# A change to a kernel

A Trainium2 kernel in Tile. Each change is traced through the code before it is run; then its result is given, and at the end why.

## The inputs

From the reference program:

~~~python
D_MODEL = 1024
BATCH = 1
SEQ = 512
DEPTH = 1
D_CONV = D_MODEL // 2
CONV_WIDTH = 31
M_INNER = D_MODEL // 2
M_HEADS = 4
M_HEAD_DIM = M_INNER // M_HEADS
QK_CONV_WIDTH = 4
CHUNK = 64
N_GROUPS = 4
E_PER_GROUP = 8
N_EXPERTS = N_GROUPS * E_PER_GROUP
TOP_K = 2
D_EXPERT = D_MODEL // 2
EXPERT_ROWS = 128
RMS_EPS = 1e-6
LN_EPS = 1e-5
IN_WIDTHS = (D_CONV, D_CONV, M_INNER, M_INNER, M_INNER, M_INNER, M_HEADS, M_HEADS, D_MODEL, D_MODEL)
D_IN = 2 * D_CONV + 4 * M_INNER + 2 * M_HEADS + 2 * D_MODEL
DEPTH_2 = 2
N_A_LAYERS = DEPTH_2 // 2
N_B_LAYERS = DEPTH_2 - N_A_LAYERS
A_HEADS = 8
A_DK = 128
A_DV = 128
A_CONV = 4
A_CHUNK = 64
A_QK = A_HEADS * A_DK
A_V = A_HEADS * A_DV
A_IN = 2 * A_QK + 2 * A_V + 2 * A_HEADS
B_HEADS = 16
B_KV_HEADS = 4
B_GROUP = B_HEADS // B_KV_HEADS
B_DH = 64
B_WINDOW = 128
B_BLOCK = 128
FFN_DIM = 2816
FFN_CONV = 3
EPS = 1e-6
_drawn_inputs = setup_inputs
def setup_inputs(seed=0):
    out = dict(first_inputs(seed))
    for name, value in second_inputs(seed + 1).items():
        if name != "x":
            out[name + "_2"] = value
    return out
def setup_inputs(seed=0):
    import zlib
    import numpy as np
    out = dict(_drawn_inputs(seed))
    spreads = {}
    factors = {'g_norm1': 6.671,
     'conv_dw_b': 5.256,
     'conv_ln_g': 8.0,
     'conv_ln_b': 6.669,
     'qk_conv_b': 7.338,
     'm_norm_g': 8.0,
     'g_norm2': 3.239,
     'b_rg': 8.0,
     'b_re': 8.0,
     'kv_norm_2': 3.631,
     'kv_b_2': 3.668,
     'b_norm_2': 6.147,
     'b_b_q_2': 8.0,
     'b_b_o_2': 9.834,
     'f_conv_b_2': 2.992,
     'b_sinks_2': 7.7}
    for name, (base, spread) in spreads.items():
        noise = np.random.default_rng([zlib.crc32(name.encode()), seed]).standard_normal(out[name].shape)
        drawn = base * np.exp(spread * noise) if base else spread * noise
        out[name] = __import__('jax').numpy.asarray(drawn.astype(out[name].dtype))
    for name, factor in factors.items():
        out[name] = (out[name] * factor).astype(out[name].dtype)
    return out
~~~

## The kernel

This version passes the check below. Parts that the changes do not touch are left out, as marked.

~~~python
from contextlib import ExitStack
import numpy as np
import concourse.bass as bass
import concourse.tile as tile
from concourse import mybir
from concourse.masks import make_identity
F32 = mybir.dt.float32
F32R = mybir.dt.float32r
I32 = mybir.dt.int32
U8 = mybir.dt.uint8
ACTF = mybir.ActivationFunctionType
ALU = mybir.AluOpType
AX = mybir.AxisListType
PSUM = bass.MemoryType.PSUM
DRAM = bass.MemoryType.DRAM
T = 512
NT = 4
D = 1024
KD = 8
EPS = 1e-6
WAITS = (24, 13)
class Net:
    def __init__(self, ctx, tc, a):
        self.ctx, self.tc, self.nc, self.a = ctx, tc, tc.nc, a
        self.pools = {}
        self.n = 0
        self.later = []
# ... lines 28 to 31 left out
        self.pools[name] = p
        return p
    def tl(self, pool, tag, shape, dt=F32, bufs=None):
        self.n += 1
        kw = {} if bufs is None else {"bufs": bufs}
        return self.pools[pool].tile(shape, dt, tag=tag, name=f"{tag}_{self.n}", **kw)
    def act(self, dt=F32, shape=(128, T)):
        return self.tl("act", "act", list(shape), dt)
    def small(self, shape, dt=F32, tag="small"):
        n = 1
        for x in shape[1:]:
            n *= x
        if n >= 24:
            return self.act(dt, shape)
        return self.tl("small", f"{tag}{shape[1:]}{dt}", list(shape), dt)
    def const(self, name, shape, dt=F32):
        return self.pools["cst"].tile(list(shape), dt, name=name, tag=name)
# ... lines 49 to 56 left out
        self.ident = self.const("ident", [128, 128])
# ... lines 58 to 65 left out
        nc.scalar.copy(out=self.pick, in_=z)
# ... lines 67 to 70 left out
    def wk_ps(self):
        return self.tl("ps", "wk", [128, T], F32, bufs=self.n_wk)
# ... lines 73 to 83 left out
        self.nc.scalar.copy(out=hi, in_=src)
        self.nc.vector.tensor_tensor(out=lo, in0=src, in1=hi.bitcast(F32), op=ALU.subtract)
    def split_act(self, src, scale=None):
# ... lines 87 to 95 left out
        for _ in self.dense_steps(p, w, x, first, last, off):
# ... lines 97 to 100 left out
        mm = self.nc.tensor.matmul
# ... lines 102 to 114 left out
        for _ in self.rsqrt_steps(y, x, n, scale, eps):
# ... lines 116 to 138 left out
    def colsums(self, p, src, first=True, last=True, c0=0):
        for i in range(NT):
            self.nc.tensor.matmul(out=p[:, c0 + i:c0 + i + 1], lhsT=src[:, i * 128:(i + 1) * 128], rhs=self.ones,
                                  start=first and i == 0, stop=last and i == NT - 1)
    def sumsq(self, p, hs, gain=None, c0=0, first=True, last=True, direct=False):
        nc = self.nc
        acc = None
        for k, h in enumerate(hs):
            sq = self.act()
# ... lines 148 to 150 left out
            elif k == 0:
                acc = sq
# ... lines 153 to 166 left out
        self.nc.scalar.copy(out=rb, in_=pb)
# ... lines 168 to 173 left out
    def rms_later(self, hs, gain, done, waits, eps=EPS):
# ... lines 175 to 177 left out
        acc, x = None, []
        for k, h in enumerate(hs):
            x.append(self.split_act(h, gain[:, k:k + 1]))
            sq = self.act()
            nc.scalar.activation(out=sq, in_=h, func=ACTF.Square)
            if acc is None:
                acc = sq
# ... lines 185 to 202 left out
        self.later = [(0, part(total, j, i)) for j in range(2) for i in range(NT)] + [(0, part(row, i)) for i in range(NT)]
        self.later[0] = waits[0], self.later[0][1]
        self.later[8] = waits[1], self.later[8][1]
        return x
    def tick(self):
        if self.later:
            n, f = self.later[0]
            if n:
                self.later[0] = n - 1, f
            else:
                self.later.pop(0)
                f()
# ... lines 215 to 225 left out
        mm = self.nc.tensor.matmul
        mm(out=p[:2 * n], lhsT=wc[:, k], rhs=x[0], start=k == 0, stop=False)
        mm(out=p[:n], lhsT=wc[:, k, :n], rhs=x[1], start=False, stop=k == KD - 1)
# ... lines 229 to 231 left out
        nc.scalar.copy(out=t[:2 * n], in_=p[:2 * n])
# ... lines 233 to 251 left out
    def ffn(self, hs, gain, w_up, taps, bias, w_down):
# ... lines 253 to 255 left out
        for half in range(2):
            av, ps = [], []
# ... lines 258 to 308 left out
class Delta:
# ... lines 310 to 332 left out
    def rows(self, name, p, n):
# ... lines 334 to 336 left out
        nc.scalar.copy(out=t[0:n], in_=p[0:n])
# ... lines 338 to 346 left out
    def delta(self, combine, first, gf, w_head, taps, dtB, alogB, onorm, w_out):
        nc = self.nc
        mm = nc.tensor.matmul
# ... lines 350 to 360 left out
        x2, x = combine(use, norms)
# ... lines 362 to 369 left out
        on = []
# ... lines 371 to 409 left out
    def dl_decays(self, p, r, dtB, alogB):
        nc = self.nc
        mm = nc.tensor.matmul
# ... lines 413 to 430 left out
        pg = self.wk_ps()
        g2 = g.rearrange("p n h -> p (n h)")
        mm(out=pg[:, 0:32], lhsT=self.tri, rhs=g2, start=True, stop=True)
        mm(out=pg[:, 32:64], lhsT=self.ones.to_broadcast([128, 128]), rhs=g2, start=True, stop=True)
# ... lines 435 to 438 left out
        pr = self.wk_ps()
# ... lines 440 to 448 left out
    def softplus(self, x, shape):
# ... lines 450 to 460 left out
        acc = n()
        nc.vector.tensor_scalar(out=acc, in0=z2, scalar1=1.0 / 17, scalar2=None, op0=ALU.mult)
        for c in (15, 13, 11, 9, 7, 5, 3):
            b = n()
            nc.vector.scalar_tensor_tensor(out=b, in0=acc, scalar=1.0 / c, in1=z2, op0=ALU.add, op1=ALU.mult)
            acc = b
# ... lines 467 to 517 left out
    def dl_pre(self, s, h):
        nc = self.nc
        mm = nc.tensor.matmul
# ... lines 521 to 561 left out
        qd, ke = self.act(), eg
# ... lines 563 to 587 left out
    def dl_blocks(self, s):
        nc = self.nc
        mm = nc.tensor.matmul
# ... lines 591 to 603 left out
        mm(out=pN[:, :w], lhsT=self.blk, rhs=M[:, :w], start=True, stop=True)
        nc.scalar.copy(out=M[:, w:], in_=pN[:, :w])
# ... lines 606 to 609 left out
        for j in range(B - 1):
            x2 = tiny("blk_t")
# ... lines 612 to 620 left out
        mm = nc.tensor.matmul
# ... lines 622 to 628 left out
        nc.scalar.copy(out=Tm, in_=pT)
# ... lines 630 to 659 left out
        mm = nc.tensor.matmul
# ... lines 661 to 663 left out
        S = None
# ... lines 665 to 705 left out
class Attn:
# ... lines 707 to 720 left out
    def attn(self, hs, g_kv, g_q, w_k, b_k, w_v, bvB, w_q, b_q, sinkB, w_o, b_o):
        nc = self.nc
        mm = nc.tensor.matmul
# ... lines 724 to 733 left out
        qs, oT, new, held, raws, outs = {}, [], [], {}, {}, [0]
        def weights(src, m):
            if m % 2 == 0:
                raws[0] = self.raw(src(m // 2), 2048)
            return self.split_w(raws[0][:, (m % 2) * 1024:(m % 2) * 1024 + 1024], 1024)
# ... lines 739 to 855 left out
    def attn_scores(self, s, qs, kk, nsink, sinkB):
# ... lines 857 to 866 left out
        ps = []
# ... lines 868 to 927 left out
    def attn_out(self, s, oT):
# ... lines 929 to 931 left out
        for j in range(2):
            self.nc.tensor.transpose(out=pq[:, j * 128:j * 128 + 128], in_=s["o"][:, j * 128:j * 128 + 128],
                                     identity=self.ident)
# ... lines 935 to 941 left out
class Mixer:
# ... lines 943 to 955 left out
    def ada_part(self, w_ada, parts, cs, b_ada, mod):
        for i in parts:
            acc = self.tl("ada", "acc", [128, 1024], F32, 1)
# ... lines 959 to 966 left out
    def ada_first(self, w_ada, cs, b_ada, mod, g_norm1, g1, xs, ts):
        nc = self.nc
        total = None
        for k, h in enumerate(xs):
            sq = self.act()
# ... lines 972 to 979 left out
        acc = self.tl("ada", "acc", [128, 1024], F32, 1)
# ... lines 981 to 987 left out
        for _ in norm:
# ... lines 989 to 1067 left out
    def ml_gates(self, w8, x, bifB):
        nc = self.nc
        mm = nc.tensor.matmul
# ... lines 1071 to 1084 left out
        mm(out=pb[:, :16], lhsT=self.tri, rhs=f2(sp), start=True, stop=False)
        mm(out=pb[:, :16], lhsT=self.ones.to_broadcast([128, 128]), rhs=f2(c), start=False, stop=True)
# ... lines 1087 to 1090 left out
        pr = self.wk_ps()
# ... lines 1092 to 1094 left out
        nc.scalar.copy(out=ur[0:4], in_=pr[0:4])
        nc.vector.tensor_tensor_scan(out=M, data0=ur[0:4], data1=ur[0:4], initial=0.0, op0=ALU.max, op1=ALU.max)
        pm = self.wk_ps()
        for n in range(NT):
            nc.tensor.transpose(out=pm[:, n * 4:n * 4 + 4], in_=M[:, n * 128:n * 128 + 128],
                                identity=self.ident[0:4, 0:4])
# ... lines 1101 to 1107 left out
    def ml_proj(self, s, h, w_kqv, x, taps, bias):
        nc = self.nc
        for j in range(2):
            n = 2 - j
            w = self.raw(w_kqv(h, j), n * 1024)
            for e in range(n):
# ... lines 1114 to 1124 left out
                else:
                    pv = self.wk_ps()
                    for i in range(NT):
                        nc.tensor.transpose(out=pv[:, i * 128:i * 128 + 128], in_=z[:, i * 128:i * 128 + 128],
                                            identity=self.ident)
# ... lines 1130 to 1136 left out
    def ml_head(self, s, h, g, out):
        nc = self.nc
        mm = nc.tensor.matmul
# ... lines 1140 to 1143 left out
        for n in range(NT):
            uc = self.ml_u[:, n, h:h + 1]
            wt = self.act()
# ... lines 1147 to 1152 left out
            if n < 3:
                nc.scalar.activation(out=wt[:, n * 128 + 128:], in_=pM[:, n * 128 + 128:], func=ACTF.Exp,
                                     scale=-1.0, bias=uc)
# ... lines 1156 to 1210 left out
    def mixer(self, c):
# ... lines 1212 to 1216 left out
        xs, ts, x = [], [], []
# ... lines 1218 to 1238 left out
        ys, ya, hm, so, sga, sgb = [], [], [None] * 4, [], [], []
# ... lines 1240 to 1273 left out
        for k in range(KD):
            t = self.act()
            nc.sync.dma_start(out=t, in_=c["xT"][k])
            xr.append(t)
        x1 = []
        for f in range(KD):
# ... lines 1280 to 1287 left out
            x1.append(t)
            self.moe_feed(f, t)
        return x1, mod
NE = 32
RB, RS = 128, 64
NBIG, NFIX = 4, 2
GROUPS = [[0, 1], [2, 3]] + [list(range(s, s + 4)) for s in range(NBIG, NE, 4)]
WHOLE = (4, 2)
STEPS = {("u", 1): [("rows", 0), ("rows_out", 1)], ("u", 2): [("turn", 0), ("silu", 1), ("parts", 2)],
         ("u", 5): [("rows", 0), ("rows_out", 1)], ("u", 7): [("copies", 1)], ("d", 3): [("y", 1)]}
# ... lines 1298 to 1301 left out
class Moe:
    def mconst(self, name, shape, dt=F32):
        return self.pools["mcst"].tile(list(shape), dt, name=name, tag=name)
    def moe_prep(self, ph):
# ... lines 1306 to 1308 left out
        for name, n, pattern, base, ch in (("rev", NE, [[-1, NE]], NE, 0), ("slot", RB, [[1, RB]], -int(BIG), 0),
                                           ("tokv", NT, [[-256, NT]], int(FAR), -2), ("bonus", NE, [[-1, NE]], NE - 1, 0),
                                           ("step", NE, [[1, NE]], 0, 0)):
            c[name] = self.mconst(name, [128, n])
            nc.gpsimd.iota(c[name], pattern=pattern, base=base, channel_multiplier=ch, allow_small_or_imprecise_dtypes=True)
        self.rev, self.slot, self.tokv, self.bonus, self.step = (c[n] for n in ("rev", "slot", "tokv", "bonus", "step"))
        for e in range(NFIX):
            nc.vector.tensor_scalar(out=self.bonus[:, e:e + 1], in0=self.bonus[:, e:e + 1], scalar1=float(FIRST * (NFIX - e)),
                                    scalar2=None, op0=ALU.add)
        self.cap = self.mconst("cap", [128, NE])
        for e in range(NFIX):
            nc.gpsimd.memset(self.cap[:, e:e + 1], float(FIRST * (NFIX - e) + 32 * RB + 31))
        nc.gpsimd.memset(self.cap[:, NFIX:NBIG], float(32 * RB + 31))
        nc.gpsimd.memset(self.cap[:, NBIG:], float(32 * RS + 31))
        i4 = self.ident.rearrange("p (n e) -> p n e", n=NT)
        self.mod32, self.agree, self.col = self.mconst("mod32", [128, NE]), self.mconst("agree", [128, 128]), self.mconst("col", [128, 1])
        self.fold = self.mconst("fold", [128, RS])
        a3 = self.agree.rearrange("p (n e) -> p n e", n=NT)
        t = self.small([128, NT])
        nc.vector.tensor_reduce(out=self.mod32, in_=self.ident.rearrange("p (n e) -> p e n", n=NT), axis=AX.X, op=ALU.add)
        nc.vector.tensor_reduce(out=t, in_=i4, axis=AX.X, op=ALU.add)
        nc.vector.scalar_tensor_tensor(out=a3, in0=self.step.unsqueeze(1).to_broadcast([128, NT, NE]), scalar=1.0,
                                       in1=t.unsqueeze(2).to_broadcast([128, NT, NE]), op0=ALU.add, op1=ALU.mult)
        nc.vector.tensor_scalar(out=self.agree, in0=self.agree, scalar1=-1.0, scalar2=None, op0=ALU.add)
        m = self.mconst("mod32_step", [128, NE])
        nc.vector.tensor_tensor(out=m, in0=self.mod32, in1=self.step, op=ALU.mult)
# ... lines 1335 to 1341 stand in the diff
        gg = self.const("gain2", [128, KD])
        nc.vector.scalar_tensor_tensor(out=gg, in0=mod[:, 32:40], scalar=1.0, in1=g2, op0=ALU.add, op1=ALU.mult)
        self.wg = self.act(shape=[128, KD, 36])
        nc.vector.tensor_tensor(out=self.wg, in0=w_r, in1=gg.unsqueeze(2).to_broadcast([128, KD, 36]), op=ALU.mult)
        p = self.wk_ps()
        for k in range(KD):
            nc.tensor.matmul(out=p[:, :36], lhsT=mod[:, 24 + k:25 + k].to_broadcast([128, 128]), rhs=w_r[:, k],
                             start=k == 0, stop=k == KD - 1)
        self.rc = self.const("rc", [128, 36])
        nc.vector.tensor_tensor(out=self.rc, in0=p[:, :36], in1=brB, op=ALU.add)
        self.gg2, self.sh2, self.xT = gg, mod[:, 24:32], []
        self.lg = self.wk_ps()
    def moe_feed(self, k, x):
        nc = self.nc
        sq, xg = self.act(), self.act()
        nc.scalar.activation(out=sq, in_=x, func=ACTF.Square)
        nc.scalar.activation(out=xg, in_=x, func=ACTF.Copy, scale=self.gg2[:, k:k + 1])
# ... lines 1359 to 1361 left out
        if k == 0:
            self.sq = sq
        elif k < KD - 1:
            nc.vector.tensor_tensor(out=self.sq, in0=self.sq, in1=sq, op=ALU.add)
        if k == KD - 2:
            self.colsums(self.lg, self.sq, False, False, 144)
        elif k == KD - 1:
            self.colsums(self.lg, sq, False, True, 144)
        if k % 4 == 0:
            self.xT.append([self.act() for _ in range(NT)])
        p = self.wk_ps()
        for i in range(NT):
            nc.tensor.transpose(out=p[:, i * 128:i * 128 + 128], in_=xg[:, i * 128:i * 128 + 128], identity=self.ident)
        for i in range(NT):
            nc.scalar.copy(out=self.xT[k // 4][i][:, (k % 4) * 128:(k % 4) * 128 + 128], in_=p[:, i * 128:i * 128 + 128])
    def moe_rows(self, r, hT):
        for xs in self.xT:
            hT.append([])
            for i, x in enumerate(xs):
                hT[-1].append(self.split_act(x, r[:, i:i + 1]))
                yield
    def first_max(self, x, n, rev, m, o):
        nc = self.nc
        bc = lambda t: t.unsqueeze(2).to_broadcast([128, NT, n])
        rv = rev.unsqueeze(1).to_broadcast([128, NT, n])
        r = self.small([128, NT])
        e, s = (self.small([128, NT, n]) for _ in range(2))
# ... lines 1389 to 1398 left out
    def router(self, r, out):
        nc = self.nc
        mm = nc.tensor.matmul
# ... lines 1402 to 1408 left out
        gm, m0, m1 = (self.small([128, NT], tag="m") for _ in range(3))
        og = self.small([128, NT, 4])
        E1, E2, oh0, oh1 = (self.small([128, NT, NE]) for _ in range(4))
# ... lines 1412 to 1417 left out
        nc.vector.tensor_tensor(out=g8(E1), in0=g8(E),
                                in1=off.rearrange("p (n g) -> p n g", g=4).unsqueeze(3).to_broadcast([128, NT, 4, 8]),
# ... lines 1420 to 1431 left out
        mm(out=pp[:, :128], lhsT=self.stri, rhs=f2(OH), start=True, stop=False)
# ... lines 1433 to 1435 left out
        one = self.ones.to_broadcast([128, 128])
        mm(out=pp[:, :128], lhsT=one, rhs=f2(C)[:, :128], start=False, stop=True)
        mm(out=pp[:, 128:128 + NE], lhsT=one, rhs=C[:, NT], start=True, stop=True)
        q, kr = self.act(shape=[128, NT, NE]), self.act(shape=[128, NE])
        nc.vector.scalar_tensor_tensor(out=f2(q), in0=f2(OH), scalar=-BIG, in1=pp[:, :128], op0=ALU.mult, op1=ALU.add)
        nc.vector.scalar_tensor_tensor(out=kr, in0=pp[:, 128:128 + NE], scalar=32.0, in1=self.bonus, op0=ALU.mult, op1=ALU.add)
        ps = self.act()
        nc.scalar.copy(out=ps[:, :128], in_=pp[:, :128])
        out.update(G=G, gm=gm, m0=m0, m1=m1, oh=(oh0, oh1), pp=ps, q=q, kr=kr)
        self.q0 = q
        yield
    def gu_ps(self):
        return self.tl("ps", "gu", [128, T], F32, bufs=4)
    def by_place(self, t):
        p, u = self.gu_ps(), self.act(shape=[128, 128])
        self.nc.tensor.transpose(out=p[:, :128], in_=t, identity=self.ident)
        self.nc.scalar.copy(out=u, in_=p[:, :128])
        self.nc.tensor.matmul(out=p[:, 128:256], lhsT=u, rhs=self.perm, start=True, stop=True)
        return p[:, 128:256]
    def moe_order(self, q, kr, **_):
# ... lines 1456 to 1461 left out
        self.perm = self.mconst("perm", [128, 128])
        nc.vector.tensor_scalar(out=self.perm, in0=self.agree, scalar1=rk, scalar2=None, op0=ALU.is_equal)
        p = self.gu_ps()
        nc.tensor.matmul(out=p[:, :NE], lhsT=self.col[0:NE].to_broadcast([NE, 128]), rhs=self.perm[0:NE, 0:NE],
                         start=True, stop=True)
        nc.tensor.matmul(out=p[:, NE:2 * NE], lhsT=kc[0:NE].to_broadcast([NE, 128]), rhs=self.perm[0:NE, 0:NE],
                         start=True, stop=True)
        self.order = self.mconst("order", [128, NE], I32)
# ... lines 1470 to 1476 stand in the diff
        nc = self.nc
        mm = nc.tensor.matmul
        d, eg = self.small([128, NT, 4]), self.small([128, NT, 4])
        se, pg, dm, ex, s1, rs = (self.small([128, NT], tag="wt") for _ in range(6))
        nc.vector.tensor_tensor(out=d, in0=G, in1=gm.unsqueeze(2).to_broadcast([128, NT, 4]), op=ALU.subtract)
        nc.scalar.activation(out=eg, in_=d, func=ACTF.Exp)
        nc.vector.tensor_reduce(out=se, in_=eg, axis=AX.X, op=ALU.add)
        nc.vector.reciprocal(out=pg, in_=se)
        wt = self.const("wtok", [128, NT, 2])
        nc.vector.tensor_tensor(out=dm, in0=m1, in1=m0, op=ALU.subtract)
        nc.scalar.activation(out=ex, in_=dm, func=ACTF.Exp)
        nc.vector.tensor_scalar(out=s1, in0=ex, scalar1=1.0, scalar2=None, op0=ALU.add)
        nc.vector.reciprocal(out=rs, in_=s1)
# ... lines 1490 to 1516 stand in the diff
        cc, cnt = self.act()[:, :w], self.act()[:, :w]
        nc.gpsimd.iota(cc, pattern=[[NE, w]], base=NE * NE, channel_multiplier=0, allow_small_or_imprecise_dtypes=True)
        b3 = lambda t: t.rearrange("p (b e) -> p b e", b=nb)
        nc.vector.tensor_tensor(out=b3(cc), in0=b3(cc), in1=self.okeys[:, :NE].unsqueeze(1).to_broadcast([128, nb, NE]),
                                op=ALU.add)
        for b in range(nb):
            nc.vector.scalar_tensor_tensor(out=b3(cnt)[:, b], in0=self.cap, scalar=float(32 * RB * b),
                                           in1=self.okeys[:, NE:], op0=ALU.add, op1=ALU.is_lt)
        no, top, ti = self.small([128, 1]), self.small([128, 16]), self.small([128, 16], I32)
# ... lines 1526 to 1530 left out
        over = self.mconst("over", [128, 2, 17], I32)
# ... lines 1532 to 1536 left out
        sh, bk, fw = self.small([128, 16]), self.small([128, 16], I32), self.small([128, 16])
        nc.vector.tensor_scalar(out=bk, in0=ti, scalar1=10, scalar2=None, op0=ALU.logical_shift_right)
        nc.vector.tensor_scalar(out=sh, in0=bk, scalar1=float(RB), scalar2=None, op0=ALU.mult)
        nc.vector.tensor_scalar(out=fw, in0=over[:, 1, :16], scalar1=float(NBIG), scalar2=float(RS - RB), op0=ALU.is_ge,
                                op1=ALU.mult)
        nc.vector.tensor_tensor(out=sh, in0=sh, in1=fw, op=ALU.add)
        nc.scalar.dma_start(out=self.od, in_=sh)
        self.over = over
    def places(self, s, q, r):
        self.nc.vector.tensor_tensor(out=s, in0=self.slot[:, :r].unsqueeze(1).to_broadcast([128, NT, r]),
                                     in1=q.unsqueeze(2).to_broadcast([128, NT, r]), op=ALU.is_equal)
    def ex_rows(self, hT, qs, xs, r):
# ... lines 1549 to 1553 left out
        for k in range(KD):
            p = self.tl("ps", "xg", [128, T], F32, bufs=2)
# ... lines 1556 to 1567 left out
            for i in range(n):
                xs[i].append(x[:, i * 2 * r:(i + 1) * 2 * r])
            yield s
    def ex_products(self, outs, l, w, first, last):
        if len(w) == 1:
            ps = ((l.bitcast(F32), w[0]),)
        else:
            wh, wl = w
            ps = ((l, wh), (l, wl)) if l.shape[-1] == 2 * RS else ((l[:, :RB], wh), (l[:, :RB], wl), (l[:, RB:], wh))
        for p, (x, y) in enumerate(ps):
            for i, o in enumerate(outs):
                self.nc.tensor.matmul(out=o, lhsT=x, rhs=y[:, i * T:(i + 1) * T], start=first and p == 0,
                                      stop=last and p == len(ps) - 1)
    def ex_split(self, src, whole):
        return (src,) if whole else self.split_w(src, 1024)
    def ex_up(self, xs, w_gu, side=lambda q: None, before=lambda q: None):
        pg, pu = self.gu_ps(), self.gu_ps()
        for q in range(4):
            w = self.raw(w_gu(q), 2048)
            before(q)
            for j in range(2):
                k = 2 * q + j
                wp = self.ex_split(w[:, j * 1024:(j + 1) * 1024], k == WHOLE[0] and xs[k].shape[-1] == 2 * RS)
# ... lines 1591 to 1606 stand in the diff
        for _ in self.turn_steps(a, u, t):
            pass
        return t
    def turn_steps(self, a, u, out):
        nc = self.nc
        p = self.tl("ps", "xg", [128, T], F32, bufs=2)
        if u is None:
            for k in range(4):
                nc.tensor.transpose(out=p[:, k * RB:(k + 1) * RB], in_=a[:, k * 128:k * 128 + 128], identity=self.ident)
# ... lines 1616 to 1618 left out
            out += [(ah[:, k * RB:(k + 1) * RB], al[:, k * RB:(k + 1) * RB]) for k in range(4)]
            return
        for j, t in enumerate((a, u)):
            for k in range(4):
                nc.tensor.matmul(out=p[:, j * 256 + k * RS:j * 256 + (k + 1) * RS], lhsT=t[:, k * 128:k * 128 + 128],
                                 rhs=self.fold, start=True, stop=True)
        yield
        s, h = self.act(), self.act(F32R)
        g, m = s[:, :256], s[:, 256:]
        nc.scalar.activation(out=g, in_=p[:, :256], func=ACTF.Silu)
        nc.vector.tensor_tensor(out=m, in0=g, in1=p[:, 256:], op=ALU.mult)
        yield
# ... lines 1631 to 1637 stand in the diff
        outs = [ys[:, i * T:(i + 1) * T] for i in range(2)]
        for q in range(2):
            w = self.raw(w_dn(q), 2048)
            for j in range(2):
                k = 2 * q + j
                wp = self.ex_split(w[:, j * 1024:(j + 1) * 1024], k == WHOLE[1] and r == RS)
                if r == RS:
# ... lines 1645 to 1652 stand in the diff
        n = D // len(ys)
# ... lines 1654 to 1660 stand in the diff
        nc.gpsimd.indirect_dma_start(out=self.yd, out_offset=bass.IndirectOffsetOnAxis(ap=rows[:r], axis=0), in_=y[:r],
                                     in_offset=None, bounds_check=2 * T - 1, oob_is_err=False)
    def three(self, outs, l, w, first, last):
        (lh, ll), (wh, wl) = l, w
        for p, (x, y) in enumerate(((lh, wh), (lh, wl), (ll, wh))):
            for i, o in enumerate(outs):
                self.nc.tensor.matmul(out=o, lhsT=x, rhs=y[:, i * T:(i + 1) * T], start=first and p == 0,
                                      stop=last and p == 2)
    def moe_experts(self, hT, w_gu, w_dn, order, rest):
        nc = self.nc
        xn = [[] for _ in GROUPS[0]]
        first = self.ex_rows(hT, [self.q0[:, :, e] for e in GROUPS[0]], xn, RB)
        next(first)
        order()
        ids, rows = {}, None
# ... lines 1676 to 1683 left out
        def weights(w, e, m):
            i = expert(e)
            return w[i, m] if e < NFIX else w[bass.ds(i, 1), m].rearrange("a p c -> (a p) c")
        def side(q):
            nonlocal t, due
            if e and rows:
                due += 16 / sides
                while due > 0.5:
                    next(rows, None)
                    due -= 1
            if q == 1 and a is not None:
                t = self.ex_turn(*a)
        def before(q):
            if e == 0:
                for _ in range(4):
# ... lines 1699 to 1701 left out
        for i, g in enumerate(GROUPS[:last + 1]):
            x, xn = xn, [[] for _ in GROUPS[i + 1]]
            rows = self.ex_rows(hT, [self.qv[:, s, 0:4] for s in GROUPS[i + 1]], xn, 256 // len(GROUPS[i + 1]))
            sides, due = 4 * (len(g) - (i == 0)), 0
            for e in g:
                b = self.ex_up(x[e - g[0]], lambda m: weights(w_gu, e, m), side, before)
# ... lines 1708 to 1714 stand in the diff
        E = mybir.EngineType
        with self.tc.manual_schedule(engines={E.PE, E.DVE, E.Activation, E.SP}):
            self.moe_steady(hT, lambda e, m: weights(w_gu, e, m), lambda e, q: weights(w_dn, e, q), xn, a)
    def moe_steady(self, hT, w_gu, w_dn, x, up):
        nc = self.nc
        seq = []
        for e in range(NBIG, NE + 1):
            seq += [(e, "u", k) for k in range(KD) if e < NE] + [(e - 1, "d", k) for k in range(4)]
        whole = lambda e, t, k: e >= NBIG and k == WHOLE[t == "d"]
        splits = [s for s in seq if not whole(*s)]
        raws, parts, late = {}, {}, []
        groups = [g for g in GROUPS if g[0] >= NBIG]
        xs, ps, ups, turns, hs, outs = {}, {}, {NBIG - 1: up}, {}, {}, {}
        for e, rows in zip(groups[0], x):
            xs[e] = rows
        rows = None
        def half(e, t, k):
            if k % 2 == 0:
                raws[e, t] = self.raw((w_gu if t == "u" else w_dn)(e, k // 2), 2048)
            return raws[e, t][:, (k % 2) * 1024:(k % 2) * 1024 + 1024]
        todo = list(seq)
        def split():
            while whole(*todo[0]):
                s = todo.pop(0)
                parts[s] = (half(*s),)
            s = todo.pop(0)
            parts[s] = self.split_w(half(*s), 1024)
            for p in late:
                p[0] -= 1
            while late and late[0][0] <= 0:
                late.pop(0)[1]()
            return s
        def step(name, e):
# ... lines 1748 to 1754 stand in the diff
                next(turns[e - 1])
            elif name == "silu":
                next(turns[e - 1], None)
# ... lines 1758 to 1764 stand in the diff
                for i, g in enumerate(groups):
                    if g[0] == e:
                        for _ in rows or ():
                            pass
                        rows = iter(())
                        if i + 1 < len(groups):
                            q = groups[i + 1]
                            new = [[] for _ in q]
                            rows = self.ex_rows(hT, [self.qv[:, s, 0:4] for s in q], new, RS)
                            xs.update(zip(q, new))
            want = min(n + AHEAD, len(seq) - 1)
            while cut < want:
                if todo:
                    if all(whole(*s) for s in todo):
                        s = todo.pop(0)
# ... lines 1780 to 1785 left out
            w = parts.pop((e, t, k))
            if t == "u":
                if k == 0:
                    ps[e] = self.gu_ps(), self.gu_ps()
                self.ex_products(ps[e], xs[e][k], w, k == 0, k == KD - 1)
            else:
                if k == 0:
                    if e == NE - 1:
                        o = outs[e] = [self.gu_ps() for _ in range(2)]
                    else:
                        y = self.tl("ps", "py", [128, D], F32, bufs=1)
                        outs[e], o = [y], [y[:, i * T:(i + 1) * T] for i in range(2)]
                if e >= NBIG:
# ... lines 1799 to 1801 left out
            for name, d in STEPS.get((t, k), ()):
                if d:
                    late.append([d, lambda name=name, e=e: step(name, e)])
# ... lines 1805 to 1811 left out
    def moe_more(self, hT, w_gu, w_dn):
        nc, tc = self.nc, self.tc
        n = nc.values_load(self.over[0:1, 0, 16:17], min_val=0, max_val=16)
        qd = self.qd.rearrange("p (e c) -> p e c", e=NE)
        raws, w = [self.tl("raw", "raw", [128, 2048]) for _ in range(2)], self.w_pair()
        with tc.For_i(0, n) as i:
# ... lines 1818 to 1824 stand in the diff
            x = [[]]
            for s in self.ex_rows(hT, [q], x, RB):
# ... lines 1827 to 1844 stand in the diff
        for j in range(2):
            for i in range(NT):
                for k in range(2):
# ... lines 1848 to 1870 stand in the diff
                c = (k % 4) * 128
                nc.tensor.transpose(out=p[:, i * 128:i * 128 + 128], in_=ys[k // 4, i, 1][:, c:c + 128], identity=self.ident)
            t = self.res()
            nc.vector.scalar_tensor_tensor(out=t, in0=p, scalar=mod[:, 40 + k:41 + k], in1=x1[k], op0=ALU.mult,
# ... lines 1875 to 1884 stand in the diff
            for k in ks:
                use(k, x[k])
        first(0)
        first(1)
        with self.tc.manual_schedule(engines={mybir.EngineType.PE}):
            for k in range(4):
                second(k)
            for k in range(4):
                third(k)
                square(k)
            uses(0)
            for k in range(4, KD):
# ... lines 1897 to 1915 stand in the diff
        nc.vector.tensor_scalar(out=t, in0=v[:, 0], scalar1=EPS, scalar2=None, op0=ALU.mult)
        nc.vector.scalar_tensor_tensor(out=v[:, 1], in0=sv[:, 1], scalar=1.0 / D, in1=t, op0=ALU.mult, op1=ALU.add)
        rr = self.rsqrt_cols(v.rearrange("p c n -> p (c n)"), 8, 1.0, 0.0)
        return rr[:, 0:4], rr[:, 4:8]
VEC = [("c", 8), ("b_ada", 48), ("g_norm1", 8), ("g_norm2", 8), ("g_final", 8), ("dw_b", 4), ("ln_g", 4), ("ln_b", 4),
# ... lines 1921 to 1930 left out
class Kernel(Net, Delta, Attn, Mixer, Moe):
    def run(self):
        nc, a = self.nc, self.a
        self.setup()
        nv, nr = sum(n for _, n in VEC), sum(n for _, n in ROW)
        vec = self.const("vec", [128, nv])
        nc.sync.dma_start(out=vec[:, :64], in_=a["vec"][:, :64])
        row = self.const("row", [128, nr])
        def load_consts():
            nc.sync.dma_start(out=vec[:, 64:], in_=a["vec"][:, 64:])
            nc.sync.dma_start(out=row, in_=a["row"].to_broadcast([128, nr]))
# ... lines 1942 to 1949 left out
        two = lambda n: lambda i: a[n][i]
# ... lines 1951 to 1954 left out
        with ExitStack() as ph:
# ... lines 1956 to 1958 left out
            with ExitStack() as q:
                self.pool("ada", 3, ctx=q)
                self.pool("ps", 1, PSUM, ctx=q)
# ... lines 1962 to 1967 left out
            with ExitStack() as q:
                self.pool("ps", 1, PSUM, ctx=q)
                self.moe_experts(hT, a["w_gu"], a["w_dn"], lambda: self.moe_order(**rt), lambda: self.router_rest(**rt))
                first = self.delta_first(a["a_g"], two("a_h"))
                self.moe_more(hT, a["w_gu"], a["w_dn"])
# ... lines 1973 to 1998 left out
def host_layout(i):
# ... lines 2000 to 2006 left out
    rows = lambda w: w.reshape(8, 128, -1).transpose(1, 0, 2).reshape(128, -1)
# ... lines 2008 to 2010 left out
    at = tiles(aw[:, :4096])
# ... lines 2012 to 2028 left out
    out = dict(
# ... lines 2030 to 2037 left out
        w_dn=i["w_e_down"][0].reshape(32, 2, 2, 128, 1024).transpose(0, 1, 3, 2, 4).reshape(32, 2, 128, 2048),
# ... lines 2039 to 2055 left out
~~~

## The check

Each version is built for the chip and then run in the instruction-level simulator with its race detector on. The run must end, and the outputs must be finite and agree with the reference within bounds. A version can fail by a data race, a semaphore race, a deadlock, NaN or inf, wrong values, a read of memory that it has not written, or a refusal by the build. The simulator fills memory that was never written with NaN and refuses most reads of bytes that still belong to an earlier tile. Tile gives a tile its slot at its first write; tiles of one tag take their slots in the order in which the code first writes them, while other ready work may be reordered; a deadlock over slots is found when the kernel is built.

## Change 1, to the kernel above

~~~diff
--- before.py
+++ after.py
@@ -1335,7 +1335,7 @@
         nc.vector.tensor_reduce(out=self.col, in_=m, axis=AX.X, op=ALU.add)
         nc.vector.tensor_tensor(out=self.fold, in0=self.ident[:, :RS], in1=self.ident[:, RS:], op=ALU.add)
         self.yd = self.pools["dram"].tile([2 * T, D], F32, name="yd")
-        self.qd = self.pools["dram"].tile([128, NE * 8], F32, name="qd")
+        self.qd = self.pools["dram"].tile([128, NE * 12], F32, name="qd")
         self.od = self.pools["dram"].tile([128, 16], F32, name="od")
     def moe_pre(self, mod, g2, w_r, brB):
         nc = self.nc
@@ -1470,7 +1470,7 @@
         nc.vector.tensor_copy(out=self.order, in_=p[:, :NE])
         self.okeys = self.act(shape=[128, 2 * NE])
         nc.vector.tensor_copy(out=self.okeys, in_=p[:, :2 * NE])
-        self.qv = self.act(shape=[128, NE, 8])
+        self.qv = self.act(shape=[128, NE, 12])
         nc.vector.tensor_copy(out=self.qv[:, :, 0:4].rearrange("p e n -> p n e"),
                               in_=self.by_place(q.rearrange("p n e -> p (n e)")).rearrange("p (n e) -> p n e", n=NT))
     def router_rest(self, G, gm, m0, m1, oh, pp, q, kr):
@@ -1490,27 +1490,39 @@
         nc.vector.tensor_tensor(out=wt[:, :, 0], in0=rs, in1=pg, op=ALU.mult)
         nc.vector.tensor_tensor(out=wt[:, :, 1], in0=wt[:, :, 0], in1=ex, op=ALU.mult)
         self.wt = wt
-        V = []
+        V = [self.act(shape=[128, NT, 2 * NE]) for _ in range(2)]
         pp3 = pp[:, :128].rearrange("p (n e) -> p n e", n=NT)
         pr = self.gu_ps()
         for j in range(2):
-            t, qj, v, s = self.small([128, NT, NE]), self.small([128, NT]), self.small([128, NT, NE]), self.act()
+            t, qj, v, s = self.small([128, NT, NE]), self.small([128, NT]), V[j], self.act()
             nc.vector.scalar_tensor_tensor(out=t, in0=pp3, scalar=-BIG, in1=oh[j], op0=ALU.add, op1=ALU.mult)
             nc.vector.tensor_reduce(out=qj, in_=t, axis=AX.X, op=ALU.add)
-            nc.vector.scalar_tensor_tensor(out=v, in0=self.tokv.unsqueeze(2).to_broadcast([128, NT, NE]), scalar=-float(j),
-                                           in1=oh[j], op0=ALU.add, op1=ALU.mult)
+            nc.vector.scalar_tensor_tensor(out=v[:, :, :NE], in0=self.tokv.unsqueeze(2).to_broadcast([128, NT, NE]),
+                                           scalar=-float(j), in1=oh[j], op0=ALU.add, op1=ALU.mult)
+            nc.vector.tensor_tensor(out=v[:, :, NE:], in0=wt[:, :, j:j + 1].to_broadcast([128, NT, NE]), in1=oh[j],
+                                    op=ALU.mult)
             self.places(s.rearrange("p (n c) -> p n c", n=NT), qj, RB)
             for n in range(NT):
-                mm(out=pr[:NE, :RB], lhsT=v[:, n], rhs=s[:, n * RB:(n + 1) * RB], start=j + n == 0, stop=j + n == 4)
-            V.append(v)
-        vs, lt = self.small([128, NT, NE]), self.act(shape=[128, RB])
-        nc.scalar.copy(out=lt[:NE], in_=pr[:NE, :RB])
-        mm(out=pr[:, RB:RB + NE], lhsT=lt[:NE], rhs=self.perm[0:NE, 0:NE], start=True, stop=True)
+                mm(out=pr[:2 * NE, :RB], lhsT=v[:, n], rhs=s[:, n * RB:(n + 1) * RB], start=j + n == 0, stop=j + n == 4)
+        vs, lt = self.act(shape=[128, NT, 2 * NE]), self.act(shape=[128, 2 * RB])
+        nc.scalar.copy(out=lt[:2 * NE, :RB], in_=pr[:2 * NE, :RB])
+        nc.scalar.copy(out=lt[NE:2 * NE, RB:].rearrange("p (e c) -> p e c", e=2),
+                       in_=pr[NE:2 * NE, :RS].unsqueeze(1).to_broadcast([NE, 2, RS]))
+        mm(out=pr[:, RB:RB + NE], lhsT=lt[:NE, :RB], rhs=self.perm[0:NE, 0:NE], start=True, stop=True)
+        pw = self.gu_ps()
+        for i in range(2):
+            mm(out=pw[:, i * NE:(i + 1) * NE], lhsT=lt[NE:2 * NE, i * RB:(i + 1) * RB],
+               rhs=self.perm[NE:2 * NE, NE:2 * NE], start=True, stop=True)
+        self.wrow = self.mconst("wrow", [128, 2, NE])
+        nc.scalar.copy(out=self.wrow.rearrange("p i e -> p (i e)"), in_=pw[:, :2 * NE])
         self.lst = self.mconst("lst", [128, NE], I32)
         nc.vector.tensor_scalar(out=self.lst, in0=pr[:, RB:RB + NE], scalar1=-1.0, scalar2=FAR, op0=ALU.mult, op1=ALU.add)
         nc.vector.tensor_tensor(out=vs, in0=V[0], in1=V[1], op=ALU.add)
-        nc.vector.tensor_copy(out=self.qv[:, :, 4:8].rearrange("p e n -> p n e"),
-                              in_=self.by_place(vs.rearrange("p n e -> p (n e)")).rearrange("p (n e) -> p n e", n=NT))
+        for i in range(2):
+            u = self.act(shape=[128, NT, NE])
+            nc.vector.tensor_copy(out=u, in_=vs[:, :, i * NE:(i + 1) * NE])
+            nc.vector.tensor_copy(out=self.qv[:, :, 4 + 4 * i:8 + 4 * i].rearrange("p e n -> p n e"),
+                                  in_=self.by_place(u.rearrange("p n e -> p (n e)")).rearrange("p (n e) -> p n e", n=NT))
         nc.scalar.dma_start(out=self.qd, in_=self.qv.rearrange("p e c -> p (e c)"))
         nb = -(-(T - RS) // RB)
         w = nb * NE
@@ -1591,16 +1603,16 @@
                 self.ex_products((pg, pu), xs[k], wp, k == 0, k == KD - 1)
                 if j:
                     side(q)
-        return self.ex_act(pg, pu, xs[0].shape[-1] // 2)
-    def ex_act(self, pg, pu, r):
+        return self.ex_act(pg, pu)
+    def ex_act(self, pg, pu, weight=None):
         nc = self.nc
         s, a = self.act(), self.act()
-        if r == RB:
+        if weight is None:
             nc.scalar.activation(out=s, in_=pg, func=ACTF.Silu)
             nc.vector.tensor_tensor(out=a, in0=s, in1=pu, op=ALU.mult)
             return a, None
         nc.scalar.copy(out=s, in_=pg)
-        nc.scalar.copy(out=a, in_=pu)
+        nc.scalar.activation(out=a, in_=pu, func=ACTF.Copy, scale=weight)
         return s, a
     def ex_turn(self, a, u):
         t = []
@@ -1631,7 +1643,7 @@
         h4 = h.rearrange("p (k e c) -> p k e c", k=4, e=2)
         self.split(h4[:, :, 0], h4[:, :, 1], m.rearrange("p (k c) -> p k c", k=4))
         out += [h[:, k * 128:(k + 1) * 128] for k in range(4)]
-    def ex_down(self, a, w_dn, rows):
+    def ex_down(self, a, w_dn, rows, weight):
         nc = self.nc
         r = RS if not isinstance(a[0], tuple) else RB
         ys = self.tl("ps", "py", [128, D], F32, bufs=1)
@@ -1645,8 +1657,8 @@
                     self.ex_products(outs, a[k], wp, k == 0, k == 3)
                 else:
                     self.three(outs, a[k], wp, k == 0, k == 3)
-        self.ex_out([ys], rows, r)
-    def ex_out(self, ys, rows, r):
+        self.ex_out([ys], rows, r, weight)
+    def ex_out(self, ys, rows, r, weight):
         nc = self.nc
         y = self.tl("y", "y", [128, D])
         t = None if r == RB else self.tl("y", "y", [128, D])
@@ -1654,7 +1666,7 @@
         for i, p in enumerate(ys):
             c = slice(i * n, i * n + n)
             if r == RB:
-                nc.scalar.copy(out=y[:, c], in_=p)
+                nc.scalar.activation(out=y[:, c], in_=p, func=ACTF.Copy, scale=weight)
             else:
                 nc.scalar.copy(out=t[:RS, c], in_=p[RS:])
                 nc.vector.tensor_tensor(out=y[:RS, c], in0=p[:RS], in1=t[:RS, c], op=ALU.add)
@@ -1708,7 +1720,7 @@
                 if e == 1:
                     rest()
                 if e:
-                    self.ex_down(t, lambda q: weights(w_dn, e - 1, q), self.lst[:, e - 1:e])
+                    self.ex_down(t, lambda q: weights(w_dn, e - 1, q), self.lst[:, e - 1:e], self.wrow[:, 0, e - 1:e])
                 a = b
             for _ in rows:
                 pass
@@ -1748,7 +1760,7 @@
             if name == "rows" or name == "rows_out":
                 next(rows, None)
             elif name == "copies":
-                ups[e] = self.ex_act(*ps.pop(e), RS)
+                ups[e] = self.ex_act(*ps.pop(e), self.wrow[:, 1, e:e + 1])
             elif name == "turn":
                 hs[e - 1] = []
                 turns[e - 1] = self.turn_steps(*ups.pop(e - 1), hs[e - 1])
@@ -1758,7 +1770,7 @@
             elif name == "parts":
                 next(turns[e - 1], None)
             elif name == "y":
-                self.ex_out(outs.pop(e), self.lst[:, e:e + 1], RS if e >= NBIG else RB)
+                self.ex_out(outs.pop(e), self.lst[:, e:e + 1], RS if e >= NBIG else RB, self.wrow[:, 0, e:e + 1])
         cut = -1
         for n, (e, t, k) in enumerate(seq):
             if t == "u" and k == 0:
@@ -1818,7 +1830,7 @@
             self.fixed = raws * 3, w
             e = nc.values_load(self.over[0:1, 0, bass.ds(i, 1)], min_val=0, max_val=31)
             c = nc.values_load(self.over[0:1, 1, bass.ds(i, 1)], min_val=0, max_val=31)
-            qv, sh, q, l = self.small([128, 8]), self.small([128, 1]), self.small([128, 4]), self.small([128, 1], I32)
+            qv, sh, q, l = self.small([128, 12]), self.small([128, 1]), self.small([128, 4]), self.small([128, 1], I32)
             nc.sync.dma_start(out=qv, in_=qd[:, bass.ds(c, 1), :].rearrange("p a c -> p (a c)"))
             nc.sync.dma_start(out=sh, in_=self.od[:, bass.ds(i, 1)])
             nc.vector.tensor_scalar(out=q, in0=qv[:, 0:4], scalar1=sh, scalar2=None, op0=ALU.subtract)
@@ -1827,18 +1839,20 @@
                 pass
             p = self.gu_ps()
             for t in range(NT):
-                nc.tensor.matmul(out=p[:, 0:1], lhsT=s[:, t, :RB].bitcast(F32), rhs=qv[:, 4 + t:5 + t],
-                                 start=t == 0, stop=t == NT - 1)
+                for i in range(2):
+                    nc.tensor.matmul(out=p[:, i:i + 1], lhsT=s[:, t, :RB].bitcast(F32), rhs=qv[:, 4 + 4 * i + t:5 + 4 * i + t],
+                                     start=t + i == 0, stop=t + i == NT)
+            w1 = self.small([128, 1])
+            nc.vector.tensor_copy(out=w1, in_=p[:, 1:2])
             nc.vector.tensor_scalar(out=l, in0=p[:, 0:1], scalar1=-1.0, scalar2=FAR, op0=ALU.mult, op1=ALU.add)
             a = self.ex_up(x[0], lambda m: w_gu[bass.ds(e, 1), m].rearrange("a p c -> (a p) c"))
-            self.ex_down(self.ex_turn(*a), lambda q: w_dn[bass.ds(e, 1), q].rearrange("a p c -> (a p) c"), l)
+            self.ex_down(self.ex_turn(*a), lambda q: w_dn[bass.ds(e, 1), q].rearrange("a p c -> (a p) c"), l, w1)
         self.fixed = None
     def moe_combine(self, x1, mod, gf, gain, use, norms):
         nc = self.nc
-        gg, g2 = self.const("gain3", [128, KD]), self.const("ones_gf2", [128, KD, 2])
+        gg, g2 = self.const("gain3", [128, KD]), self.const("gf2", [128, KD])
         nc.vector.tensor_tensor(out=gg, in0=gf, in1=gain, op=ALU.mult)
-        nc.vector.memset(g2[:, :, 0], 1.0)
-        nc.vector.tensor_tensor(out=g2[:, :, 1], in0=gf, in1=gf, op=ALU.mult)
+        nc.vector.tensor_tensor(out=g2, in0=gf, in1=gf, op=ALU.mult)
         x2, x = [], []
         yv = self.yd.rearrange("(n p k) (j d) -> j n k p d", p=128, k=2, j=2)
         ys = {}
@@ -1848,23 +1862,16 @@
                     y = self.act()
                     nc.sync.dma_start(out=y, in_=yv[j, i, k])
                     ys[j, i, k] = y
-        rows = self.wk_ps()
+        acc = [self.act(), self.act()]
         def columns():
-            t, p = self.act(), self.wk_ps()
-            nc.scalar.copy(out=t[0:2], in_=rows[0:2])
-            for i in range(NT):
-                nc.tensor.transpose(out=p[:, 2 * i:2 * i + 2], in_=t[0:2, i * 128:i * 128 + 128], identity=self.ident[0:2, 0:2])
+            p = self.wk_ps()
+            for j in range(2):
+                self.colsums(p, acc[j], j == 0, j == 1, j * NT)
             return p
         def first(j):
             for i in range(NT):
                 a, b = ys[j, i, 0], ys[j, i, 1]
-                nc.scalar.activation(out=a, in_=a, func=ACTF.Copy, scale=self.wt[:, i, 0:1])
-                if j and i % 2:
-                    nc.scalar.activation(out=b, in_=b, func=ACTF.Copy, scale=self.wt[:, i, 1:2])
-                    nc.gpsimd.tensor_tensor(out=b, in0=b, in1=a, op=ALU.add)
-                else:
-                    nc.vector.scalar_tensor_tensor(out=b, in0=b, scalar=self.wt[:, i, 1:2], in1=a, op0=ALU.mult,
-                                                   op1=ALU.add)
+                (nc.gpsimd if j and i % 2 else nc.vector).tensor_tensor(out=b, in0=b, in1=a, op=ALU.add)
         def second(k):
             p = self.wk_ps()
             for i in range(NT):
@@ -1875,10 +1882,14 @@
                                            op1=ALU.add)
             x2.append(t)
         def square(k):
+            if k == 0:
+                nc.scalar.activation(out=acc[0], in_=x2[k], func=ACTF.Square)
+                nc.vector.tensor_scalar(out=acc[1], in0=acc[0], scalar1=g2[:, k:k + 1], scalar2=None, op0=ALU.mult)
+                return
             sq = self.act()
             nc.scalar.activation(out=sq, in_=x2[k], func=ACTF.Square)
-            self.later.append((1, lambda: nc.tensor.matmul(out=rows[0:2], lhsT=g2[:, k], rhs=sq, start=k == 0,
-                                                           stop=k == KD - 1)))
+            nc.vector.scalar_tensor_tensor(out=acc[1], in0=sq, scalar=g2[:, k:k + 1], in1=acc[1], op0=ALU.mult, op1=ALU.add)
+            (nc.gpsimd if k < 5 else nc.vector).tensor_tensor(out=acc[0], in0=acc[0], in1=sq, op=ALU.add)
         def third(k):
             x.append(self.split_act(x2[k], gg[:, k:k + 1]))
         def uses(*ks):
@@ -1897,19 +1908,17 @@
                 second(k)
             for k in range(4, KD):
                 square(k)
-            uses(1, 2)
-            while self.later:
-                self.tick()
+            uses(1, 2, 3)
             row = norms(columns())
             for k in range(4, KD):
                 third(k)
-            uses(3, 4, 5)
+            uses(4, 5)
             row()
             uses(6, 7)
         return x2, x
     def two_norms(self, sums):
         nc = self.nc
-        sv = sums[:, :8].rearrange("p (n c) -> p c n", c=2)
+        sv = sums[:, :8].rearrange("p (c n) -> p c n", c=2)
         v = self.small([128, 2, NT])
         t = self.small([128, NT])
         nc.vector.tensor_scalar(out=v[:, 0], in0=sv[:, 0], scalar1=1.0 / D, scalar2=EPS, op0=ALU.mult, op1=ALU.add)
~~~

### Trace

1. Hunks in order.
- `qd` DRAM tile and `qv` widen from 8 to 12 columns per expert.
- `router_rest`: `V[j]` become `[128,NT,64]` act tiles with a weight half; `pr` matmuls write 64 partitions; `lt` widens to 256; new `pw` (tag gu), const `wrow`; two `by_place` calls fill `qv[:,:,4:12]`.
- `ex_act` takes `weight` in place of `r`; `ex_down` and `ex_out` take `weight`.
- Call sites pass `wrow[:,0,e-1]`, `wrow[:,1,e]`, `wrow[:,0,e]`.
- `moe_more`: `qv` small of 12, two columns of `p`, new `w1`.
- `moe_combine`: `g2` becomes `[128,KD]`; `rows` removed, two `acc` tiles; `columns` uses `colsums`; `first` is a plain add; `square` rewritten; tick loop removed; `uses` regrouped.
- `two_norms`: layout `(c n)`.

2. First group in `pr`. `lhsT=v[:, n]` is `[128,64]`, output `pr[:64, :128]`. `start=j + n == 0` holds only at (0,0); `stop` at (1,3), where j+n=4. All eight matmuls cover the same two quadrants and columns. Rows 0..31 receive token codes, rows 32..63 weights per expert and slot. The code is nonzero, the weight is `wt*oh`, and `s` selects by position `qj`. A token with position 128 or more matches no slot. The sum is one term per (expert, slot).

3. `lt` and the `pw` matmuls. `lt[:64, :128]` is written by the first copy, `lt[32:64, 128:256]` by the second (slots 0..63 twice). Reads are `lt[:32,:128]`, `lt[32:64,0:128]`, `lt[32:64,128:256]`, all written. Both operands start at partition 32, as the Trainium skill, TensorE: Matmul & The Clock Gate, asks of a row position. Is `perm[32:64,32:64]` the same as `perm[0:32,0:32]`? `a3[p,n,e] = (e+1)*t[p,n] - 1` gives e in the diagonal block and -1 elsewhere, and `perm` compares with `rk`. `by_place` already multiplies by the whole `perm`, so all four blocks serve. The lines that form `rk` are left out.

4. Do row tiles collide in a bank? The matmul into `pr[:, 128:160]` uses rows 0..31; the two `pw` matmuls use rows 32..63 and `pw = self.gu_ps()` is a separate live tile, hence another bank. The two `pw` matmuls share one row tile. The second `start=True` clears bits only; columns 0:32 keep their data and nothing accumulates afterwards. The ScalarE copies of `pr` precede the matmul through `lt`, and the VectorE read for `lst` follows it.

5. Slots of tag gu (4). `rest()` runs at e==1 after `ex_up` returned, whose `pg`, `pu` are consumed by `ex_act`. `pr`, `pw`, and two `by_place` tiles make four; each is released by reads that depend only on earlier writes. No cycle appears. The act pool gains about four live tiles in `router_rest`, and the later act pool of `moe_combine` two `acc`; their sizes are left out, so the totals cannot be formed. `qv` is 384 floats, within the 512 of an act slot; `V` 256.

6. Is `wrow` written before its first read? In the loop, `if e == 1: rest()` stands before `if e: self.ex_down(..., self.wrow[:, 0, e - 1:e])`. e=0 reads nothing, e=1 reads column 0 after the write. `ex_up` calls `self.ex_act(pg, pu)` with no weight, the former RB branch. Its callers are places 0..3 (`256 // 2 = 128` rows) and `moe_more` (RB), so the branch matches.

7. Is each weight applied once? Places 0..2: `ex_down` with r=RB scales `y` by `wrow[:,0]`, partition = slot. Place 3: `step("y")` passes RB and `wrow[:,0,3]`. Places 4..31: `ex_act(..., wrow[:,1,e])` scales `pu`, whose 128 rows are hi and lo halves of 64 slots; `wrow[:,1]` repeats slots 0..63 twice, and `fold` sums the halves afterwards. The product silu(g)*u and the down projection are linear in u. The RS branch of `ex_out` ignores `weight`. Empty slots get weight 0 and a row index FAR outside `bounds_check`. `first` then only adds the two rows per token.

8. `moe_more` flags. Order (t,i): (0,0) start, (0,1), (1,0) ... (3,1) where t+i=4=NT gives stop; (3,0) has 3. The Trainium skill, PSUM — Partial Sum Buffer, gives this idiom: the first matmul clears the bits of the bank, column 1 finds its bit clear and overwrites at (0,1), later ones add. Both columns span 128 partitions. `qv` columns 4+t and 8+t run to 11. `qd` viewed with e=32 has c=12 and is stored after both `by_place` copies. `small([128,12])` stays under 24 and gets its own tag. `w1` shares a tag with `sh`; `sh` is finished once `q` is formed, so even one slot suffices. `w1` and `l` are both VectorE reads of `p`.

9. `columns`. j=0: `colsums(p, acc[0], True, False, 0)` writes columns 0..3, start at i=0 only. j=1 writes columns 4..7, no start, stop at i=3. Every column is written once onto a clear bit. `(c n)` with c=2 gives `sv[:,0]` = columns 0..3 (plain squares) and `sv[:,1]` = 4..7 (weighted by gf squared), the same meaning as the old ones/gf2 pair.

10. `square`. k=0 writes `acc[0]`, then `acc[1] = acc[0]*g2[:,0]`. At k=1 GpSimd overwrites `acc[0]`; Tile orders that after the VectorE read. k=1..4 add on GpSimd with SBUF operands only, k=5..7 on VectorE. All inputs start at partition 0. The `acc` tiles take slots at k=0, after the 16 `ys` loads and `second(0..3)`, so the order of `tile()` calls is of no consequence.

11. The manual PE order: `second(0..3)`, `uses(0)`, `second(4..7)`, `uses(1,2,3)`, `colsums`, `uses(4,5)`, `row()`, `uses(6,7)`. `x[0..3]` exist before `uses(1,2,3)`; `third(4..7)` precede `uses(4,5)`. `colsums` depends on squares that need only earlier PE work. One wk slot is freed by dropping `rows`. The removed tick loop drained only entries that `square` no longer appends.

12. Weighing. No fault certain on the printed lines was found. The riskiest new accesses are the partition-32 matmuls on `perm[NE:2*NE, NE:2*NE]`, kept out of `pr` by `pw = self.gu_ps()`, and the interleaved columns in `moe_more`, closed by `start=t + i == 0`. Remaining exposure lies in act-pool slot pressure, which cannot be counted. The forecast is a pass.

Verdict before the run: it passes the check (chance of passing: 72 in 100).

### Result

The version passed the check. It also gave the right result on a Trainium2 chip.

## Why change 1 passed

A near version failed with a data race:

~~~text
PsumBankConflict: PSUM bank conflict (core 0): PE WRITE(gu_899_4091) and the earlier PE WRITE(gu_899_4091) both use PSUM bank 4, partitions 0-31, and nothing orders them: the earlier instruction is PE instruction #1891 and engine PE is only synchronized with PE instructions through #1887. PSUM collision: two Tensor Engine matmuls from different row tiles (stationary operands at SBUF partitions 0 and 32, tiling mode 32x128) write the same PSUM bank quadrant (partitions 0-127 and 0-127) without ordering. The PE array runs different row tiles of one tiling mode concurrently; on trn2 this is NRT error 1004 (PSUM_COLLISION) at 4 or more fp32 columns per matmul and silently wrong sums at 1-2 colum [cut]
~~~

From that version to this one:

~~~diff
--- before.py
+++ after.py
@@ -1510,9 +1510,10 @@
                        in_=pr[NE:2 * NE, :RS].unsqueeze(1).to_broadcast([NE, 2, RS]))
         mm(out=pr[:, RB:RB + NE], lhsT=lt[:NE, :RB], rhs=self.perm[0:NE, 0:NE], start=True, stop=True)
+        pw = self.gu_ps()
         for i in range(2):
-            mm(out=pr[:, RB + (i + 1) * NE:RB + (i + 2) * NE], lhsT=lt[NE:2 * NE, i * RB:(i + 1) * RB],
+            mm(out=pw[:, i * NE:(i + 1) * NE], lhsT=lt[NE:2 * NE, i * RB:(i + 1) * RB],
                rhs=self.perm[NE:2 * NE, NE:2 * NE], start=True, stop=True)
         self.wrow = self.mconst("wrow", [128, 2, NE])
-        nc.scalar.copy(out=self.wrow.rearrange("p i e -> p (i e)"), in_=pr[:, RB + NE:RB + 3 * NE])
+        nc.scalar.copy(out=self.wrow.rearrange("p i e -> p (i e)"), in_=pw[:, :2 * NE])
         self.lst = self.mconst("lst", [128, NE], I32)
         nc.vector.tensor_scalar(out=self.lst, in0=pr[:, RB:RB + NE], scalar1=-1.0, scalar2=FAR, op0=ALU.mult, op1=ALU.add)
~~~

The most exposed place is the group of small matmuls after the `pr` accumulation in `router_rest`. The matmul into `pr[:, RB:RB + NE]` takes `lhsT=lt[:NE, :RB]`, rows from partition 0. The two new ones take `lhsT=lt[NE:2 * NE, ...]`, rows from partition 32. All three write 128 partitions. The Trainium skill, PSUM — Partial Sum Buffer, states the deciding rule: different row tiles may not write one bank at the same time, and software must order them.

`pw = self.gu_ps()` keeps it right. `pr` is still live, since the read for `self.lst` comes later, so `pw` takes another bank.

The near version wrote the pair to `pr[:, RB + (i + 1) * NE:RB + (i + 2) * NE]`, columns 160..223, beside columns 128..159 of the same bank. The message names one tile, `gu_899_4091`, on both sides, bank 4, stationary partitions 0 and 32, with #1891 unsynchronized (PE synchronized only through #1887). The pair is likely the partition-0 matmul and the `i = 0` matmul. Message and skill agree on error 1004 at 4 or more columns; these matmuls write 32. The near version on a chip: not run. Before the change only the partition-0 matmul stood there, so no second row tile met it in `pr`.

The trace in hindsight. Step 4 decided it: it asked about row tiles and closed on `pw = self.gu_ps()`, the line the near version lacked.

Two details were off, neither of them decisive. In step 4 only the first ScalarE copy of `pr` is ordered before the `pr` matmul through `lt`; the second writes a part of `lt` which that matmul does not read, and it is ordered because Tile serializes two engines on one bank. Step 5 overcounts the act tiles of `router_rest`: `V`, `lt` and `vs` already came from the act pool before the change, so only the two `u` tiles are new in its own lines, and one more comes from the second `by_place` call.

Step 3 rested on the left-out lines forming `rk`, steps 5 and 12 on the unprinted act-pool size, step 11 on the left-out `use` that `uses` calls. The pass settles the slot and `perm` doubts for these inputs.

To carry over. When a change adds matmuls whose stationary operand starts at a different 32-partition group than a neighbouring matmul's, in the same tiling mode and with outputs in the same 32-partition quadrant, check that their outputs lie in separate PSUM banks, as those of separate live tiles do, or that a wait or an explicit drain orders them; disjoint columns within one bank are still one bank.
